# A change to a kernel

A Trainium2 kernel in Tile. Each change is traced through the code before it is run; then its result is given, and at the end why.

## The inputs

From the reference program:

~~~python
D_MODEL = 1024
BATCH = 1
SEQ = 1024
DEPTH = 1
CHUNK = 64
Q_BLOCK = 128
MIX = D_MODEL
W_LRU = MIX // 2
LRU_BLOCKS = 8
LRU_BW = W_LRU // LRU_BLOCKS
LRU_C = 8.0
CONV_A = 4
SB_HEADS = 4
SB_DH = MIX // 4 // SB_HEADS
SB_W = SB_HEADS * SB_DH
DF_HEADS = 4
DF_DV = MIX // 4 // DF_HEADS
DF_DQK = DF_DV // 2
DF_W = DF_HEADS * DF_DV
D_FF = ((8 * D_MODEL // 3 + 255) // 256) * 256
CONV_FF = 3
EPS = 1e-6
IN_SIZES = [W_LRU, W_LRU, SB_W, SB_W, SB_W, DF_W, DF_W, DF_W]
P_IN = sum(IN_SIZES)
kernel_name = 'hybrid_rglru_stickbreak_diffattn_convffn'
_drawn_inputs = setup_inputs
def setup_inputs(seed: int = 0) -> dict:
    key = jax.random.key(seed)
    ks = jax.random.split(key, 24)
    f32 = jnp.float32
    def nrm(k, shape, fan_in):
        return jax.random.normal(k, shape, f32) * (fan_in ** -0.5)
    def gain(k, shape):
        return 1.0 + 0.02 * jax.random.normal(k, shape, f32)
    def small(k, shape):
        return 0.01 * jax.random.normal(k, shape, f32)
    a_c = jax.random.uniform(ks[8], (DEPTH, W_LRU), f32, minval=0.9, maxval=0.999)
    a_base = a_c ** (1.0 / LRU_C)
    return {
        'x': jax.random.normal(ks[0], (BATCH, SEQ, D_MODEL), f32),
        'norm1_g': gain(ks[1], (DEPTH, D_MODEL)),
        'w_in': nrm(ks[2], (DEPTH, D_MODEL, P_IN), D_MODEL),
        'conv_a_w': nrm(ks[3], (DEPTH, CONV_A, W_LRU), CONV_A),
        'conv_a_b': small(ks[4], (DEPTH, W_LRU)),
        'w_rgate': nrm(ks[5], (DEPTH, LRU_BLOCKS, LRU_BW, LRU_BW), LRU_BW),
        'b_rgate': small(ks[6], (DEPTH, W_LRU)),
        'w_igate': nrm(ks[7], (DEPTH, LRU_BLOCKS, LRU_BW, LRU_BW), LRU_BW),
        'b_igate': small(ks[9], (DEPTH, W_LRU)),
        'lru_lambda': jnp.log(a_base) - jnp.log1p(-a_base),
        'lam_q1': 0.1 * jax.random.normal(ks[10], (DEPTH, DF_DQK), f32),
        'lam_k1': 0.1 * jax.random.normal(ks[11], (DEPTH, DF_DQK), f32),
        'lam_q2': 0.1 * jax.random.normal(ks[12], (DEPTH, DF_DQK), f32),
        'lam_k2': 0.1 * jax.random.normal(ks[13], (DEPTH, DF_DQK), f32),
        'subln_g': gain(ks[14], (DEPTH, DF_DV)),
        'w_out': nrm(ks[15], (DEPTH, MIX, D_MODEL), MIX),
        'norm2_g': gain(ks[16], (DEPTH, D_MODEL)),
        'w_ff_up': nrm(ks[17], (DEPTH, D_MODEL, 2 * D_FF), D_MODEL),
        'conv_ff_w': nrm(ks[18], (DEPTH, CONV_FF, 2 * D_FF), CONV_FF),
        'conv_ff_b': small(ks[19], (DEPTH, 2 * D_FF)),
        'w_ff_down': nrm(ks[20], (DEPTH, D_FF, D_MODEL), D_FF),
        'final_g': gain(ks[21], (D_MODEL,)),
    }
def setup_inputs(seed=0):
    import zlib
    import numpy as np
    out = dict(_drawn_inputs(seed))
    spreads = {}
    factors = {'norm1_g': 2.986,
     'b_rgate': 31.432,
     'b_igate': 30.299,
     'lam_q2': 200.0,
     'subln_g': 26.122,
     'norm2_g': 4.36,
     'conv_ff_b': 23.028,
     'final_g': 20.753,
     'conv_a_b': 3.01}
    for name, (base, spread) in spreads.items():
        noise = np.random.default_rng([zlib.crc32(name.encode()), seed]).standard_normal(out[name].shape)
        drawn = base * np.exp(spread * noise) if base else spread * noise
        out[name] = __import__('jax').numpy.asarray(drawn.astype(out[name].dtype))
    for name, factor in factors.items():
        out[name] = (out[name] * factor).astype(out[name].dtype)
    return out
~~~

## The kernel

This version passes the check below.

~~~python
from contextlib import ExitStack
import concourse.bass as bass
import concourse.tile as tile
from concourse import bass_utils, mybir
from concourse.masks import make_identity
from concourse._compat import with_exitstack
F32 = mybir.dt.float32
F32R = mybir.dt.float32r
I32 = mybir.dt.int32
AF = mybir.ActivationFunctionType
ALU = mybir.AluOpType
PSUM = bass.MemoryType.PSUM
DRAM = bass.MemoryType.DRAM
P = 128
S = 1024
D = 1024
KT = D // P
HALF = 512
EPS = 1e-6
D_FF = 2816
NF = D_FF // P
LRU_C = 8.0
DF_SCALE = 32.0 ** -0.5
SB_SCALE = 64.0 ** -0.5
SLOPES = [2.0 ** (-2.0 * (h + 1)) for h in range(4)]
NEG = -1.0e30
LAM_INIT = 0.8 - 0.6 * 1.0
FILL_0 = 8.0
FILL_D = 2.6
FILL_S = 2.6
@with_exitstack
def hybrid_trunk(ctx: ExitStack, tc: tile.TileContext, x, norm1_g, w_in, conv_a_w, conv_a_b,
                 w_rgate, b_rgate, w_igate, b_igate, lru_lambda, lam_q1, lam_k1, lam_q2, lam_k2,
                 subln_g, w_out, norm2_g, w_ff_up, conv_ff_w, conv_ff_b, w_ff_down, final_g, out):
    nc = tc.nc
    V, A, G, T = nc.vector, nc.scalar, nc.gpsimd, nc.tensor
    const = ctx.enter_context(tc.tile_pool(name="const", bufs=1))
    small = ctx.enter_context(tc.tile_pool(name="small", bufs=4))
    big = ctx.enter_context(tc.tile_pool(name="big", bufs=6))
    wst = ctx.enter_context(tc.tile_pool(name="wst", bufs=2))
    dram = ctx.enter_context(tc.tile_pool(name="dram", bufs=1, space=DRAM))
    ps2 = ctx.enter_context(tc.tile_pool(name="ps2", bufs=2, space=PSUM))
    bc = ExitStack()
    ps1 = bc.enter_context(tc.tile_pool(name="ps1", bufs=1, space=PSUM))
    def b16(name, shape=(P, 8, HALF)):
        return big.tile(list(shape), F32R, tag="b16", name=name)
    def two_banks(name):
        return ps2.tile([P, S], F32, tag="two", name=name)
    def bank_t(name):
        return ps1.tile([P, HALF], F32, tag="tp", name=name, bufs=2)
    jobs = []
    job_no = {}
    dma_done = [0]
    split_done = [0]
    parts = {}
    raws = {}
    def add_cols(name, w2d, c0):
        job_no[name] = len(jobs)
        jobs.append((name, w2d[:, c0:c0 + P].rearrange("(k p) c -> p k c", p=P), True, None))
    def add_row(name, w2d, k, dst=None):
        job_no[name] = len(jobs)
        jobs.append((name, w2d[k * P:(k + 1) * P, :], False, dst))
    def load_to(n):
        while dma_done[0] < min(n, len(jobs)):
            name, src, cols, _ = jobs[dma_done[0]]
            shape = [P, 8, P] if cols else [P, D]
            raw = wst.tile(shape, F32, tag="wraw", name=f"raw_{name}")
            nc.sync.dma_start(raw, src)
            raws[dma_done[0]] = raw
            dma_done[0] += 1
    def split_to(n):
        load_to(n)
        while split_done[0] < min(n, len(jobs)):
            i = split_done[0]
            name, src, cols, dst = jobs[i]
            shape = [P, 8, P] if cols else [P, D]
            if dst is None:
                hi = wst.tile(shape, F32R, tag="whi", name=f"hi_{name}")
                lo = wst.tile(shape, F32R, tag="wlo", name=f"lo_{name}")
            else:
                hi, lo = dst()
            raw = raws.pop(i)
            A.copy(hi, raw)
            V.tensor_tensor(lo, raw, hi, ALU.subtract)
            parts[name] = (hi, lo)
            split_done[0] += 1
    def weights(name):
        n = job_no[name]
        split_to(n + 1)
        load_to(n + 2)
        return parts.pop(name)
    def ahead(name, more=1):
        n = job_no[name]
        split_to(n + 1 + more)
        load_to(n + 3)
    FT = {}
    for p in range(2):
        FT[f"dk{p}"], FT[f"dq{p}"], FT[f"dv{p}"] = 2048 + P * p, 1792 + P * p, 2304 + P * p
        FT[f"sk{p}"], FT[f"sq{p}"], FT[f"sv{p}"] = 1280 + P * p, 1024 + P * p, 1536 + P * p
    for c in range(4):
        FT[f"xa{c}"], FT[f"ya{c}"] = P * c, 512 + P * c
    first = ["xa0", "ya0", "dk0", "dq0", "dv0"]
    later = ["dk1", "dq1", "dv1", "xa1", "sk0", "sq0", "sv0", "ya1", "sk1", "sq1", "sv1", "xa2",
             "ya2", "xa3", "ya3"]
    for nm in first + later:
        add_cols(nm, w_in[0], FT[nm])
    STREAM = [6, 0, 1, 7]
    KEEP = [4, 2, 3, 5]
    kept = {}
    keep_dst = {}
    for grp in range(4):
        for kt in STREAM:
            add_row(f"wo{grp}_{kt}", w_out[0], kt)
        if grp == 0:
            for kt in KEEP:
                add_row(f"wo{grp}_{kt}", w_out[0], kt, lambda kt=kt: keep_dst["f"](kt))
    NG = NF // 2
    dws = {}
    def down_dst(f):
        g, q = f // 2, f % 2
        if q == 0:
            dws[g] = b16(f"dw_{g}", (P, 2, 2, D))
        return dws[g][:, q, 0, :], dws[g][:, q, 1, :]
    for g in range(NG + 1):
        if g < NG:
            for f in (2 * g, 2 * g + 1):
                add_cols(f"u{f}", w_ff_up[0], f * P)
                add_cols(f"u{NF + f}", w_ff_up[0], (NF + f) * P)
        if g > 0:
            for f in (2 * g - 2, 2 * g - 1):
                add_row(f"wd{f}", w_ff_down[0], f, lambda f=f: down_dst(f))
    ident = const.tile([P, P], F32, name="ident")
    make_identity(nc, ident)
    zero = const.tile([P, P], F32, name="zero")
    bones = const.tile([P, P], F32, name="bones")
    pcol = const.tile([P, 32], F32, name="pcol")
    fcol = const.tile([P, 4 * 44], F32, name="fcol")
    gsub = const.tile([P, 1], F32, name="gsub")
    nlam = const.tile([P, 1], F32, name="nlam")
    spc = const.tile([P, 8], F32, name="spc")
    dfs = const.tile([P, 2], F32, name="dfs")
    caw = lambda k, c: pcol[:, 4 * k + c:4 * k + c + 1]
    cab = lambda c: pcol[:, 16 + c:17 + c]
    brg = lambda c: pcol[:, 20 + c:21 + c]
    big_b = lambda c: pcol[:, 24 + c:25 + c]
    ffw = lambda k, f: fcol[:, 44 * k + f:44 * k + f + 1]
    ffb = lambda f: fcol[:, 132 + f:133 + f]
    def rsqrt_col(ss, scale):
        v = small.tile([P, 1], F32, tag="rv", name="rv")
        y = small.tile([P, 1], F32, tag="ry", name="ry")
        q = small.tile([P, 1], F32, tag="rq", name="rq")
        V.tensor_scalar(v, ss, scale, EPS, ALU.mult, ALU.add)
        A.activation(y, v, AF.Sqrt)
        V.reciprocal(y, y)
        V.scalar_tensor_tensor(q, y, y, v, ALU.mult, ALU.mult)
        V.tensor_scalar(q, q, -0.5, 1.5, ALU.mult, ALU.add)
        V.tensor_tensor(y, y, q, ALU.mult)
        return y
    def transpose_split(hn, hh, hl, t):
        q = (t % 4) * P
        for j in range(2):
            ps = bank_t(f"tp_{t}_{j}").rearrange("p (a b) -> p a b", a=4)
            for k in range(4):
                T.transpose(out=ps[:, k, :], in_=hn[:, (4 * j + k) * P:(4 * j + k + 1) * P], identity=ident)
            h = hh[:, 4 * j:4 * j + 4, q:q + P]
            A.copy(h, ps)
            V.tensor_tensor(hl[:, 4 * j:4 * j + 4, q:q + P], ps, h, ALU.subtract)
    def normed(xt, gb, hn, t):
        ss = small.tile([P, 1], F32, tag="ss", name="ss")
        A.activation(hn, xt, AF.Square, accum_out=ss)
        r = rsqrt_col(ss, 1.0 / D)
        V.scalar_tensor_tensor(hn, xt, r, gb, ALU.mult, ALU.mult)
    qk_dram = {}
    mix_dram = {}
    att_stack = ExitStack()
    att = att_stack.enter_context(tc.tile_pool(name="att", bufs=1))
    def at4(name):
        return att.tile([P, S + 8], F32, tag="at", name=name, bufs=5)
    def lr(name):
        return att.tile([P, S + 8], F32, tag="lr", name=name, bufs=5)
    def c2(name, dt=F32R):
        return att.tile([P, HALF], dt, tag="c2", name=name, bufs=8)
    gb1 = att.tile([P, S], F32, tag="o", name="gb1")
    xts = []
    for t in range(8):
        xt = (lr if t < 5 else at4)(f"x1_{t}")[:, 0:D]
        nc.sync.dma_start(xt, x[0, t * P:(t + 1) * P, :])
        if t == 0:
            nc.sync.dma_start(gb1, norm1_g.broadcast_to([P, D]))
        if t == 2:
            load_to(2)
        xts.append(xt)
    hTh = [b16("hTh0"), b16("hTh1")]
    hTl = [b16("hTl0"), b16("hTl1")]
    def mm3(ps, hi, lo, k, h, cs):
        T.matmul(ps, lhsT=hi[:, k, :], rhs=hTh[h][:, k, cs], start=(k == 0), stop=False)
        T.matmul(ps, lhsT=hi[:, k, :], rhs=hTl[h][:, k, cs], start=False, stop=False)
        T.matmul(ps, lhsT=lo[:, k, :], rhs=hTh[h][:, k, cs], start=False, stop=(k == KT - 1))
    def setup():
        G.memset(zero, 0.0)
        G.memset(bones, 0.0)
        G.memset(bones[0:64, 0:64], 1.0)
        G.memset(bones[64:128, 64:128], 1.0)
        for h in range(4):
            G.memset(dfs[64 * (h % 2):64 * (h % 2) + 64, h // 2:h // 2 + 1], DF_SCALE / SLOPES[h])
        prow = c2("prow", F32)[0:32, 0:P]
        r0 = 0
        for t, n in ((conv_a_w, 16), (conv_a_b, 4), (b_rgate, 4), (b_igate, 4), (lru_lambda, 4)):
            flat = t.rearrange("a b c -> (a b c)") if len(t.shape) == 3 else t.rearrange("a b -> (a b)")
            nc.sync.dma_start(prow[r0:r0 + n, :], flat.rearrange("(r p) -> r p", p=P))
            r0 += n
        pt = bank_t("pt")
        T.transpose(out=pt[:, 0:32], in_=prow, identity=ident[0:32, 0:32])
        V.tensor_copy(pcol, pt[:, 0:32])
        for hh in range(2):
            nc.sync.dma_start(gsub[64 * hh:64 * hh + 64, :], subln_g.rearrange("a d -> d a"))
        V.tensor_scalar(gsub, gsub, 1.0 - LAM_INIT, None, ALU.mult)
        wk = c2("wk", F32)
        lq = wk[:, 0:128].rearrange("p (a b) -> p a b", a=4)
        for j, t in enumerate((lam_q1, lam_k1, lam_q2, lam_k2)):
            nc.sync.dma_start(lq[:, j, :], t.broadcast_to([P, 32]))
        lprod = wk[:, 128:192].rearrange("p (a b) -> p a b", a=2)
        ls = wk[:, 192:194]
        V.tensor_tensor(lprod, lq[:, 0::2, :], lq[:, 1::2, :], ALU.mult)
        V.tensor_reduce(ls, lprod, mybir.AxisListType.X, ALU.add)
        A.activation(ls, ls, AF.Exp)
        V.tensor_tensor(nlam, ls[:, 1:2], ls[:, 0:1], ALU.subtract)
        V.tensor_scalar(nlam, nlam, -LAM_INIT, None, ALU.add)
        lam = pcol[:, 28:32]
        nl, ab, z, z2, po = (wk[:, 200 + 8 * j:204 + 8 * j] for j in range(5))
        V.tensor_scalar(nl, lam, -1.0, None, ALU.mult)
        V.tensor_tensor(ab, lam, nl, ALU.min)
        A.activation(ab, ab, AF.Exp)
        V.tensor_scalar(z, ab, 2.0, None, ALU.add)
        V.reciprocal(z, z)
        V.tensor_tensor(z, z, ab, ALU.mult)
        V.tensor_tensor(z2, z, z, ALU.mult)
        V.memset(po, 1.0 / 15.0)
        for n in (13, 11, 9, 7, 5, 3, 1):
            V.tensor_tensor(po, po, z2, ALU.mult)
            V.tensor_scalar(po, po, 1.0 / n, None, ALU.add)
        V.tensor_tensor(po, po, z, ALU.mult)
        V.tensor_scalar(po, po, 2.0, None, ALU.mult)
        V.tensor_scalar(nl, nl, 0.0, None, ALU.max)
        V.tensor_tensor(po, po, nl, ALU.add)
        V.tensor_scalar(spc[:, 0:4], po, -LRU_C, None, ALU.mult)
        V.tensor_scalar(spc[:, 4:8], po, LRU_C, None, ALU.mult)
    def setup_ff():
        cfw = conv_ff_w.rearrange("a b (r p) -> (a b r) p", p=P)
        cfb = conv_ff_b.rearrange("a (r p) -> (a r) p", p=P)
        for j in range(2):
            frow = c2(f"frow{j}", F32)[0:88, 0:P]
            if j == 0:
                nc.sync.dma_start(frow, cfw[0:88])
            else:
                nc.sync.dma_start(frow[0:44], cfw[88:132])
                nc.sync.dma_start(frow[44:88], cfb)
            pf = bank_t(f"pf{j}")
            T.transpose(out=pf[:, 0:88], in_=frow, identity=ident[0:88, 0:88])
            V.tensor_copy(fcol[:, 88 * j:88 * j + 88], pf[:, 0:88])
    tab = att.tile([P, S], F32, name="tab")
    def setup_tab():
        tabi = at4("tabi")[:, 0:S].bitcast(I32)
        G.iota(tabi, pattern=[[-1, S]], base=896, channel_multiplier=1)
        V.tensor_copy(tab, tabi)
        V.scalar_tensor_tensor(tab, tab, -1.0, tab, ALU.mult, ALU.min)
        G.memset(tab[0:64, S - 64:S], NEG)
    def spill(key, n, scale):
        feats = P // n
        dt = dram.tile([n, 2, feats, S], F32, name=f"d_{key}")
        qk_dram[key] = dt
        def consume(h, ps):
            cs = slice(h * HALF, (h + 1) * HALF)
            hi = c2(f"sh_{key}_{h}")
            lo = c2(f"sl_{key}_{h}")
            src = ps
            if scale is not None:
                src = c2(f"sf_{key}_{h}", F32)
                A.activation(src, ps, AF.Identity, scale=scale)
            A.copy(hi, src)
            V.tensor_tensor(lo, src, hi, ALU.subtract)
            nc.sync.dma_start(dt[:, 0, :, cs], hi.bitcast(F32))
            nc.sync.dma_start(dt[:, 1, :, cs], lo.bitcast(F32))
        return consume
    vts = {}
    def values(key):
        def consume(h, ps):
            if h == 0:
                vts[key] = att.tile([P, 8, 2, 2, 64], F32R, tag="vt", name=f"v_{key}", bufs=2)
            vt = vts[key]
            sf = c2(f"vf_{key}_{h}", F32)
            A.copy(sf, ps)
            tp = bank_t(f"vp_{key}_{h}")
            tpv = tp.rearrange("p (a b c) -> p a b c", a=4, b=2)
            for tb in range(4):
                T.transpose(out=tp[:, tb * P:(tb + 1) * P], in_=sf[:, tb * P:(tb + 1) * P], identity=ident)
            hi = vt[:, 4 * h:4 * h + 4, :, 0, :]
            A.copy(hi, tpv)
            V.tensor_tensor(vt[:, 4 * h:4 * h + 4, :, 1, :], tpv, hi, ALU.subtract)
        return consume
    lru = {}
    def branch_x(c):
        def consume(h, ps):
            if h == 0:
                lru[c] = {"xa": lr(f"xa_{c}")}
                G.memset(lru[c]["xa"][:, 0:3], 0.0)
            A.copy(lru[c]["xa"][:, 3 + h * HALF:3 + (h + 1) * HALF], ps)
            if h == 1:
                recur_gates(c)
        return consume
    def branch_y(c):
        def consume(h, ps):
            if h == 0:
                lru[c]["ya"] = lr(f"ya_{c}")
            A.copy(lru[c]["ya"][:, h * HALF:(h + 1) * HALF], ps)
            if h == 1:
                recur_scan(c)
        return consume
    def recur_gates(c):
        st = lru[c]
        xa = st["xa"]
        xc = lr(f"xc_{c}")[:, 0:S]
        A.activation(xc, xa[:, 3:3 + S], AF.Identity, bias=cab(c), scale=caw(3, c))
        for k in (2, 1, 0):
            V.scalar_tensor_tensor(xc, xa[:, k:k + S], caw(k, c), xc, ALU.mult, ALU.add)
        wg = []
        for nm, w in (("r", w_rgate), ("i", w_igate)):
            raw = c2(f"g{nm}_{c}", F32)
            G.memset(raw[:, 0:P], 0.0)
            for b in range(2):
                nc.sync.dma_start(raw[64 * b:64 * b + 64, 64 * b:64 * b + 64], w[0, 2 * c + b])
            gh = att.tile([P, P], F32R, tag="gw", name=f"gh{nm}_{c}", bufs=4)
            gl = att.tile([P, P], F32R, tag="gw", name=f"gl{nm}_{c}", bufs=4)
            V.tensor_copy(gh, raw[:, 0:P])
            V.tensor_tensor(gl, raw[:, 0:P], gh, ALU.subtract)
            wg.append((gh, gl))
        st["r"] = lr(f"r_{c}")[:, 0:S]
        st["i"] = lr(f"i_{c}")[:, 0:S]
        for h in range(2):
            cs = slice(h * HALF, (h + 1) * HALF)
            xh = c2(f"xh_{c}_{h}")
            xl = c2(f"xl_{c}_{h}")
            A.copy(xh, xc[:, cs])
            V.tensor_tensor(xl, xc[:, cs], xh, ALU.subtract)
            for nm, (gh, gl), b in (("r", wg[0], brg(c)), ("i", wg[1], big_b(c))):
                gp = bank_t(f"gp{nm}_{c}_{h}")
                T.matmul(gp, lhsT=gh, rhs=xh, start=True, stop=False)
                T.matmul(gp, lhsT=gh, rhs=xl, start=False, stop=False)
                T.matmul(gp, lhsT=gl, rhs=xh, start=False, stop=True)
                A.activation(st[nm][:, cs], gp, AF.Sigmoid, bias=b)
        V.tensor_tensor(st["i"], st["i"], xc, ALU.mult)
    def recur_scan(c):
        st = lru[c]
        r, i, ya = st["r"], st["i"], st["ya"][:, 0:S]
        a = lr(f"a_{c}")[:, 0:S]
        th = lr(f"th_{c}")[:, 0:S]
        A.activation(a, r, AF.Exp, scale=spc[:, c:c + 1])
        A.activation(th, r, AF.Tanh, scale=spc[:, 4 + c:5 + c])
        V.tensor_tensor(r, a, a, ALU.mult)
        V.scalar_tensor_tensor(th, r, 1.0, th, ALU.add, ALU.mult)
        A.activation(th, th, AF.Sqrt)
        A.activation(ya, ya, AF.Gelu_apprx_tanh)
        V.tensor_tensor(i, i, th, ALU.mult)
        V.tensor_tensor_scan(th, a, i, 0.0, ALU.mult, ALU.add)
        V.tensor_tensor(th, th, ya, ALU.mult)
        store_mixed(c, th, f"a{c}")
        lru.pop(c)
    def store_mixed(kt, o, name):
        md = dram.tile([2, P, S], F32, name=f"m_{kt}")
        mix_dram[kt] = md
        for h in range(2):
            cs = slice(h * HALF, (h + 1) * HALF)
            hi = c2(f"mh_{name}_{h}")
            lo = c2(f"ml_{name}_{h}")
            A.copy(hi, o[:, cs])
            V.tensor_tensor(lo, o[:, cs], hi, ALU.subtract)
            nc.sync.dma_start(md[0, :, cs], hi.bitcast(F32))
            nc.sync.dma_start(md[1, :, cs], lo.bitcast(F32))
    consumers = {}
    for p in range(2):
        consumers[f"dk{p}"] = spill(f"dk{p}", 4, None)
        consumers[f"dq{p}"] = spill(f"dq{p}", 4, dfs[:, p:p + 1])
        consumers[f"dv{p}"] = values(f"dv{p}")
        consumers[f"sk{p}"] = spill(f"sk{p}", 2, None)
        consumers[f"sq{p}"] = spill(f"sq{p}", 2, None)
        consumers[f"sv{p}"] = values(f"sv{p}")
    for c in range(4):
        consumers[f"xa{c}"] = branch_x(c)
        consumers[f"ya{c}"] = branch_y(c)
    def project(name, early=False):
        hi, lo = weights(name)
        for h in range(2):
            if early:
                ps = two_banks(f"pj_{name}_{h}")[:, 0:HALF]
            else:
                ps = ps1.tile([P, HALF], F32, tag="pj", name=f"pj_{name}_{h}")
            for k in range(KT):
                mm3(ps, hi, lo, k, h, slice(0, HALF))
                if h == 0 and k == 5:
                    ahead(name)
                if k == KT - 1:
                    consumers[name](h, ps)
                yield
    done = set(first)
    def all_projections():
        for nm in later:
            yield from project(nm)
            done.add(nm)
    filler = all_projections()
    debt = [0.0]
    PIECE = 0.65
    def fill(us):
        debt[0] += us
        while debt[0] > 0:
            debt[0] -= PIECE
            if next(filler, "end") == "end":
                debt[0] = 0.0
                return
    def need(*names):
        while not all(n in done for n in names):
            next(filler)
    q0 = {}
    hn1 = {}
    def norm1(t):
        hn1[t] = at4(f"hn1_{t}")[:, 0:D]
        normed(xts[t], gb1, hn1[t], t)
    norm1(0)
    for tp in range(4):
        for t in (2 * tp, 2 * tp + 1):
            if t < 7:
                norm1(t + 1)
            transpose_split(hn1[t], hTh[t // 4], hTl[t // 4], t)
        if tp == 0:
            w0 = weights(first[0])
            ahead(first[0])
            w1 = weights(first[1])
            q0 = {first[0]: (w0, two_banks("pq0")), first[1]: (w1, two_banks("pq1"))}
        for nm in first[:2]:
            (hi, lo), ps = q0[nm]
            for k in range(KT):
                mm3(ps[:, tp * 256:(tp + 1) * 256], hi, lo, k, tp // 2,
                    slice((tp % 2) * 256, (tp % 2) * 256 + 256))
    setup()
    setup_tab()
    ahead(first[1])
    consumers[first[0]](0, q0[first[0]][1][:, 0:HALF])
    consumers[first[0]](1, q0[first[0]][1][:, HALF:S])
    consumers[first[1]](0, q0[first[1]][1][:, 0:HALF])
    consumers[first[1]](1, q0[first[1]][1][:, HALF:S])
    for nm in first[2:]:
        for _ in project(nm, early=True):
            pass
    setup_ff()
    def scores(ps, W, mms):
        Wr = (W + 255) // 256 * 256
        for c0 in range(0, Wr, 512):
            n = min(512, Wr - c0)
            for m, (l, r) in enumerate(mms):
                T.matmul(ps[:, c0:c0 + n], lhsT=l, rhs=r[:, c0:c0 + n], start=(m == 0), stop=(m == len(mms) - 1))
    stacks = {}
    def load_stack(kind, h):
        p, hh = h // 2, h % 2
        st = b16(f"st_{kind}{h}", (P, 4, S))
        stacks[kind, h] = st
        dqt, dkt = qk_dram[f"{kind}q{p}"], qk_dram[f"{kind}k{p}"]
        if kind == "d":
            for sub in range(2):
                e = 2 * hh + sub
                nc.sync.dma_start(st[:, 2 * sub, :].bitcast(F32),
                                  dqt[e:e + 1].rearrange("a h p t -> a (h p) t").broadcast_to([2, 64, S]))
                for hl in range(2):
                    nc.sync.dma_start(st[64 * hl:64 * hl + 64, 2 * sub + 1, :].bitcast(F32),
                                      dkt[e:e + 1, hl].broadcast_to([2, 32, S]))
        else:
            nc.sync.dma_start(st[:, 0, :].bitcast(F32), dqt[hh:hh + 1].rearrange("a h p t -> (a h p) t"))
            for hl in range(2):
                nc.sync.dma_start(st[:, 1 + hl, :].bitcast(F32), dkt[hh:hh + 1, hl].broadcast_to([2, 64, S]))
    def part_a(kind, h, i):
        W = P * (i + 1)
        st = stacks[kind, h]
        if kind == "d":
            mx = small.tile([P, 2], F32, tag="mx", name=f"mx_{h}_{i}")
            sm = small.tile([P, 2], F32, tag="sm", name=f"sm_{h}_{i}")
            es = []
            for sub in range(2):
                ps = two_banks(f"sd_{h}_{i}_{sub}")
                scores(ps, W, [(st[:, 2 * sub, i * P:(i + 1) * P], st[:, 2 * sub + 1, :])])
                e = at4(f"e_{h}_{i}_{sub}")
                V.tensor_tensor_reduce(e[:, 0:W], ps[:, 0:W], tab[:, S - W:S], SLOPES[h], 3.0 * NEG,
                                       ALU.add, ALU.max, mx[:, sub:sub + 1])
                V.tensor_scalar(mx[:, sub:sub + 1], mx[:, sub:sub + 1], -1.0, None, ALU.mult)
                A.activation(e[:, 0:W], e[:, 0:W], AF.Exp, bias=mx[:, sub:sub + 1], accum_out=sm[:, sub:sub + 1])
                es.append(e)
            return es, sm
        ps = two_banks(f"ss_{h}_{i}")
        q = st[:, 0, i * P:(i + 1) * P]
        scores(ps, W, [(q, st[:, 1, :]), (q, st[:, 2, :])])
        gam = at4(f"gam_{h}_{i}")
        bet = at4(f"bet_{h}_{i}")
        A.activation(gam[:, 0:W], ps[:, 0:W], AF.Sigmoid, scale=-SB_SCALE)
        A.activation(bet[:, 0:W], ps[:, 0:W], AF.Sigmoid, scale=SB_SCALE)
        for t, fv in ((gam, 1.0), (bet, 0.0)):
            G.affine_select(out=t[:, W - P:W], in_=t[:, W - P:W], pattern=[[-1, P]],
                            compare_op=ALU.is_ge, fill=fv, base=-1, channel_multiplier=1)
        G.memset(gam[:, W:W + 1], 1.0)
        return gam, bet
    def part_b(kind, h, i, held):
        W = P * (i + 1)
        if kind == "d":
            es, sm = held
            V.reciprocal(sm, sm)
            V.tensor_tensor(sm[:, 1:2], sm[:, 1:2], nlam, ALU.mult)
            V.tensor_scalar(es[1][:, 0:W], es[1][:, 0:W], sm[:, 1:2], None, ALU.mult)
            V.scalar_tensor_tensor(es[0][:, 0:W], es[0][:, 0:W], sm[:, 0:1], es[1][:, 0:W], ALU.mult, ALU.add)
            return es[0]
        gam, bet = held
        V.tensor_tensor_scan(gam[:, 0:W][:, ::-1], gam[:, 0:W][:, ::-1], gam[:, 0:W][:, ::-1],
                             1.0, ALU.mult, ALU.bypass)
        V.tensor_tensor(bet[:, 0:W], bet[:, 0:W], gam[:, 1:W + 1], ALU.mult)
        return bet
    def weighted(ptiles, vt, hh, j, o, name):
        av = ps1.tile([P, 256], F32, tag="av", name=f"av_{name}")
        held = None
        def gather(c, hi, lo):
            for kb in range(2):
                vv = vt[:, 2 * c + kb, hh, :, :].rearrange("p a b -> p (a b)")
                T.matmul(av, lhsT=vv, rhs=hi[:, kb, :], start=(c == 0 and kb == 0), stop=False)
                T.matmul(av, lhsT=vv, rhs=lo[:, kb, :], start=False, stop=(c == j and kb == 1))
        for c in range(j + 1):
            tp = bank_t(f"pt_{name}_{c}").rearrange("p (a b c) -> p a b c", a=2, b=2)
            for kb in range(2):
                for qi in range(2):
                    src = zero if (c == j and kb == 1 and qi == 0) else \
                        ptiles[qi][:, (2 * c + kb) * P:(2 * c + kb + 1) * P]
                    T.transpose(out=tp[:, kb, qi, :], in_=src, identity=ident)
            hi = c2(f"ph_{name}_{c}").rearrange("p (a b) -> p a b", a=2)
            lo = c2(f"pl_{name}_{c}").rearrange("p (a b) -> p a b", a=2)
            tpv = tp.rearrange("p a b c -> p a (b c)")
            A.copy(hi, tpv)
            V.tensor_tensor(lo, tpv, hi, ALU.subtract)
            if held is not None:
                gather(*held)
            held = (c, hi, lo)
            yield
        yield
        gather(*held)
        mine = slice(64 * hh, 64 * hh + 64)
        other = slice(64 - 64 * hh, 128 - 64 * hh)
        sh = c2(f"sh_{name}", F32)
        A.copy(sh[mine, 0:256], av[other])
        V.tensor_tensor(o[mine, 256 * j:256 * j + 256], av[mine], sh[mine, 0:256], ALU.add)
    def sub_norm(p, o):
        for c in range(2):
            cs = slice(c * HALF, (c + 1) * HALF)
            sq = c2(f"sq_{p}_{c}", F32)
            A.activation(sq, o[:, cs], AF.Square)
            ps = bank_t(f"ssq_{p}_{c}")
            T.matmul(ps, lhsT=bones, rhs=sq, start=True, stop=True)
            v = c2(f"nv_{p}_{c}", F32)
            y = c2(f"ny_{p}_{c}", F32)
            V.tensor_scalar(v, ps, 1.0 / 64, EPS, ALU.mult, ALU.add)
            A.activation(y, v, AF.Ln)
            A.activation(y, y, AF.Exp, scale=-0.5)
            V.tensor_tensor(sq, y, y, ALU.mult)
            V.tensor_tensor(sq, sq, v, ALU.mult)
            V.tensor_scalar(sq, sq, -0.5, 1.5, ALU.mult, ALU.add)
            V.tensor_tensor(y, y, sq, ALU.mult)
            V.scalar_tensor_tensor(o[:, cs], o[:, cs], gsub, y, ALU.mult, ALU.mult)
        store_mixed(6 + p, o, f"d{p}")
    heads = [("d", h) for h in range(4)] + [("s", h) for h in range(4)]
    tiles = [(kind, h, i) for kind, h in heads for i in range(8)]
    outs = {}
    mixed = {}
    def finish(kind, h, j):
        p = h // 2
        if (kind, h) == ("s", 3):
            cs = slice(256 * j, 256 * j + 256)
            if j % 2 == 0:
                mixed[j // 2] = (b16(f"mh{j // 2}"), b16(f"ml{j // 2}"))
            mh, ml = mixed[j // 2]
            ms = slice((j % 2) * 256, (j % 2) * 256 + 256)
            A.copy(mh[:, 5, ms], outs[kind, p][:, cs])
            V.tensor_tensor(ml[:, 5, ms], outs[kind, p][:, cs], mh[:, 5, ms], ALU.subtract)
        elif j == 3 and h % 2 == 1:
            if kind == "d":
                sub_norm(p, outs[kind, p])
            else:
                store_mixed(4 + p, outs[kind, p], f"s{p}")
    def steps(gen, n):
        for _ in range(n):
            if next(gen, "end") == "end":
                return
    load_stack("d", 0)
    load_stack("d", 1)
    held = {}
    probs = {}
    pending = None
    RATE = {"d": FILL_D, "s": FILL_S}
    fill(FILL_0)
    held[0] = part_a(*tiles[0])
    for n, (kind, h, i) in enumerate(tiles):
        p, hh, j = h // 2, h % 2, i // 2
        r = RATE[kind] * (0.5 + 0.5 * (i + 1) / 4.5)
        if i == 0:
            if hh == 0:
                outs[kind, p] = None
        fill(0.35 * r)
        if pending is not None:
            gen, fin_args, nst = pending
            steps(gen, (nst + 1) // 2 if i % 2 == 0 else 99)
            if i % 2 == 1:
                finish(*fin_args)
                pending = None
        if n + 1 < len(tiles):
            k2, h2, i2 = tiles[n + 1]
            if i2 == 0:
                need(f"{k2}k{h2 // 2}", f"{k2}q{h2 // 2}", f"{k2}v{h2 // 2}")
                if (k2, h2) not in stacks:
                    load_stack(k2, h2)
            if i2 == 4:
                hn_ = heads.index((k2, h2)) + 1
                if hn_ < 8 and heads[hn_] not in stacks:
                    k3, h3 = heads[hn_]
                    need(f"{k3}k{h3 // 2}", f"{k3}q{h3 // 2}")
                    load_stack(k3, h3)
        fill(0.3 * r)
        probs[i % 2] = part_b(kind, h, i, held.pop(n))
        if n + 1 < len(tiles):
            held[n + 1] = part_a(*tiles[n + 1])
        fill(0.35 * r)
        if i % 2 == 1:
            if outs[kind, p] is None:
                outs[kind, p] = att.tile([P, S], F32, tag="o", name=f"o_{kind}{p}")
            pending = (weighted([probs[0], probs[1]], vts[f"{kind}v{p}"], hh, j, outs[kind, p], f"{kind}{h}_{j}"),
                       (kind, h, j), j + 2)
    while next(filler, "end") != "end":
        pass
    gen, fin_args, _ = pending
    steps(gen, 99)
    finish(*fin_args)
    for h in range(2):
        mh, ml = mixed[h]
        cs = slice(h * HALF, (h + 1) * HALF)
        for kt in STREAM + KEEP[:-1]:
            nc.sync.dma_start(mh[:, kt, :].bitcast(F32), mix_dram[kt][0, :, cs])
            nc.sync.dma_start(ml[:, kt, :].bitcast(F32), mix_dram[kt][1, :, cs])
    att_stack.close()
    fin = ctx.enter_context(tc.tile_pool(name="fin", bufs=1))
    acc = [fin.tile([P, D], F32, name=f"acc_{t}") for t in range(8)]
    tmp_stack = ExitStack()
    tmp = tmp_stack.enter_context(tc.tile_pool(name="tmpc", bufs=1))
    keep_dst["f"] = lambda kt: (tmp.tile([P, D], F32R, name=f"kh_{kt}"), tmp.tile([P, D], F32R, name=f"kl_{kt}"))
    gb2 = tmp.tile([P, D], F32, name="gb2")
    nc.sync.dma_start(gb2, norm2_g.broadcast_to([P, D]))
    for t in range(8):
        nc.sync.dma_start(acc[t], x[0, t * P:(t + 1) * P, :])
    h2h, h2l = [None, None], [None, None]
    hns = {}
    def norm2(t):
        hn = tmp.tile([P, D], F32, tag="hn", name=f"hn2_{t}", bufs=2)
        normed(acc[t], gb2, hn, t)
        hns[t] = hn
    def norm2_t(t):
        if t % 4 == 0:
            h2h[t // 4], h2l[t // 4] = b16(f"h2h{t // 4}"), b16(f"h2l{t // 4}")
        transpose_split(hns.pop(t), h2h[t // 4], h2l[t // 4], t)
    for grp in range(4):
        toks = (2 * grp, 2 * grp + 1)
        pss = {t: two_banks(f"oc_{t}") for t in toks}
        for ki, kt in enumerate(STREAM + KEEP):
            if kt in kept:
                hi, lo = kept[kt]
            else:
                nm = f"wo{grp}_{kt}"
                hi, lo = weights(nm)
                ahead(nm)
                if kt in KEEP:
                    kept[kt] = (hi, lo)
            for t in toks:
                mh, ml = mixed[t // 4]
                tsl = slice((t % 4) * P, (t % 4 + 1) * P)
                for n in range(2):
                    ns = slice(n * HALF, (n + 1) * HALF)
                    T.matmul(pss[t][:, ns], lhsT=mh[:, kt, tsl], rhs=hi[:, ns], start=(ki == 0), stop=False)
                    T.matmul(pss[t][:, ns], lhsT=mh[:, kt, tsl], rhs=lo[:, ns], start=False, stop=False)
                    T.matmul(pss[t][:, ns], lhsT=ml[:, kt, tsl], rhs=hi[:, ns], start=False, stop=(ki == 7))
            if ki == 3 and grp > 0:
                for t in (2 * grp - 2, 2 * grp - 1):
                    norm2_t(t)
        for t in toks:
            V.tensor_tensor(acc[t], acc[t], pss[t], ALU.add)
            norm2(t)
    def up_half(ps, hi, lo, h):
        for k in range(KT):
            hs = slice(h * HALF, (h + 1) * HALF)
            T.matmul(ps[:, hs], lhsT=hi[:, k, :], rhs=h2h[h][:, k, :], start=(k == 0), stop=False)
            T.matmul(ps[:, hs], lhsT=hi[:, k, :], rhs=h2l[h][:, k, :], start=False, stop=False)
            T.matmul(ps[:, hs], lhsT=lo[:, k, :], rhs=h2h[h][:, k, :], start=False, stop=(k == KT - 1))
    wa = weights("u0")
    pa = two_banks("up_0")
    up_half(pa, *wa, 0)
    ahead("u0")
    wb = weights(f"u{NF}")
    pb_ = two_banks(f"up_{NF}")
    up_half(pb_, *wb, 0)
    for t in (6, 7):
        norm2_t(t)
    up_half(pa, *wa, 1)
    up_half(pb_, *wb, 1)
    ahead(f"u{NF}")
    tmp_stack.close()
    bc.close()
    ff = ctx.enter_context(tc.tile_pool(name="ff", bufs=1))
    psd = ctx.enter_context(tc.tile_pool(name="psd", bufs=2, space=PSUM))
    early = {0: pa, NF: pb_}
    def up(f):
        if f in early:
            ps = early.pop(f)
        else:
            hi, lo = weights(f"u{f}")
            ps = two_banks(f"up_{f}")
            up_half(ps, hi, lo, 0)
            ahead(f"u{f}", 2 if (f >= NF and f % 2 == 1 and f > NF + 1) else 1)
            up_half(ps, hi, lo, 1)
        cv = ff.tile([P, S], F32, tag="cv", name=f"cv_{f}", bufs=4)
        A.activation(cv, ps, AF.Identity, bias=ffb(f), scale=ffw(2, f))
        for k in (1, 0):
            d = 2 - k
            V.scalar_tensor_tensor(cv[:, d:], ps[:, 0:S - d], ffw(k, f), cv[:, d:], ALU.mult, ALU.add)
        return cv
    def gated(f):
        ga = up(f)
        A.activation(ga, ga, AF.Silu)
        va = up(NF + f)
        V.tensor_tensor(va, va, ga, ALU.mult)
        gh = ff.tile([P, S], F32R, tag="g", name=f"gh_{f}", bufs=6)
        gl = ff.tile([P, S], F32R, tag="g", name=f"gl_{f}", bufs=6)
        A.copy(gh, va)
        V.tensor_tensor(gl, va, gh, ALU.subtract)
        return gh, gl
    gfin = ff.tile([P, D], F32, name="gfin")
    nc.sync.dma_start(gfin, final_g.rearrange("(a d) -> a d", a=1).broadcast_to([P, D]))
    def down(g, gs, last):
        for q in range(2):
            weights(f"wd{2 * g + q}")
        dw = dws.pop(g)
        for t in range(8):
            ts_ = slice(t * P, (t + 1) * P)
            ps = psd.tile([P, D], F32, tag="dn", name=f"dn_{g}_{t}")
            for n in range(2):
                ns = slice(n * HALF, (n + 1) * HALF)
                for q in range(2):
                    gh, gl = gs[q]
                    T.matmul(ps[:, ns], lhsT=gh[:, ts_], rhs=dw[:, q, 0, ns], start=(q == 0), stop=False)
                    T.matmul(ps[:, ns], lhsT=gh[:, ts_], rhs=dw[:, q, 1, ns], start=False, stop=False)
                    T.matmul(ps[:, ns], lhsT=gl[:, ts_], rhs=dw[:, q, 0, ns], start=False, stop=(q == 1))
            V.tensor_tensor(acc[t], acc[t], ps, ALU.add)
            if t == 4 and not last:
                ahead(f"wd{2 * g + 1}")
            if last:
                ss = small.tile([P, 1], F32, tag="ss", name="ss")
                o = ff.tile([P, D], F32, tag="cv", name=f"o_{t}", bufs=4)
                A.activation(o, acc[t], AF.Square, accum_out=ss)
                r = rsqrt_col(ss, 1.0 / D)
                V.scalar_tensor_tensor(o, acc[t], r, gfin, ALU.mult, ALU.mult)
                nc.sync.dma_start(out[0, t * P:(t + 1) * P, :], o)
    prev = None
    for g in range(NG):
        gs = [gated(f) for f in (2 * g, 2 * g + 1)]
        if prev is not None:
            down(*prev, False)
        prev = (g, gs)
    down(*prev, True)
_INS = ['x', 'norm1_g', 'w_in', 'conv_a_w', 'conv_a_b', 'w_rgate', 'b_rgate', 'w_igate', 'b_igate',
        'lru_lambda', 'lam_q1', 'lam_k1', 'lam_q2', 'lam_k2', 'subln_g', 'w_out', 'norm2_g',
        'w_ff_up', 'conv_ff_w', 'conv_ff_b', 'w_ff_down', 'final_g']
_OUTS = [((1, 1024, 1024), 'float32')]
def kernel(**inputs):
    import numpy as _np
    import concourse.bacc as _bacc
    import concourse.tile as _tile
    from concourse import mybir as _mybir
    from concourse.bass_utils import run_bass_kernel_spmd as _run
    nc = _bacc.Bacc("TRN2", target_bir_lowering=False, num_devices=1)
    arrays, args = {}, []
    for name in _INS:
        a = _np.ascontiguousarray(inputs[name])
        arrays[f"in_{name}_dram"] = a
        args.append(nc.dram_tensor(f"in_{name}_dram", a.shape, _mybir.dt.from_np(a.dtype), kind="ExternalInput").ap())
    for i, (shape, dtype) in enumerate(_OUTS):
        dt = _mybir.dt.from_np(_np.dtype(dtype))
        args.append(nc.dram_tensor(f"out_{i}_dram", shape, dt, kind="ExternalOutput").ap())
    with _tile.TileContext(nc) as tc:
        hybrid_trunk(tc, *args)
    r = _run(nc, [arrays], core_ids=[0])
    return r.results[0]["out_0_dram"]
~~~

## The check

Each version is built for the chip and then run in the instruction-level simulator with its race detector on. The run must end, and the outputs must be finite and agree with the reference within bounds. A version can fail by a data race, a semaphore race, a deadlock, NaN or inf, wrong values, a read of memory that it has not written, or a refusal by the build. The simulator fills memory that was never written with NaN and refuses most reads of bytes that still belong to an earlier tile. Tile gives a tile its slot at its first write; tiles of one tag take their slots in the order in which the code first writes them, while other ready work may be reordered; a deadlock over slots is found when the kernel is built.

## Change 1, to the kernel above

~~~diff
--- before.py
+++ after.py
@@ -25,6 +25,7 @@
 SLOPES = [2.0 ** (-2.0 * (h + 1)) for h in range(4)]
 NEG = -1.0e30
 LAM_INIT = 0.8 - 0.6 * 1.0
+RSQRT_SEED = 0x5F3759DF
 FILL_0 = 8.0
 FILL_D = 2.6
 FILL_S = 2.6
@@ -100,7 +101,7 @@
     for c in range(4):
         FT[f"xa{c}"], FT[f"ya{c}"] = P * c, 512 + P * c
     first = ["xa0", "ya0", "dk0", "dq0", "dv0"]
-    later = ["dk1", "dq1", "dv1", "xa1", "sk0", "sq0", "sv0", "ya1", "sk1", "sq1", "sv1", "xa2",
+    later = ["dk1", "dq1", "dv1", "sk0", "sq0", "sv0", "xa1", "ya1", "sk1", "sq1", "sv1", "xa2",
              "ya2", "xa3", "ya3"]
     for nm in first + later:
         add_cols(nm, w_in[0], FT[nm])
@@ -155,6 +156,19 @@
         V.scalar_tensor_tensor(q, y, y, v, ALU.mult, ALU.mult)
         V.tensor_scalar(q, q, -0.5, 1.5, ALU.mult, ALU.add)
         V.tensor_tensor(y, y, q, ALU.mult)
+        return y
+    def rsqrt_bits(ss, n, scale):
+        v = small.tile([P, n], F32, tag="bv", name="bv", bufs=2)
+        y = small.tile([P, n], F32, tag="by", name="by", bufs=2)
+        q = small.tile([P, n], F32, tag="bq", name="bq", bufs=2)
+        V.tensor_scalar(v, ss, scale, EPS, ALU.mult, ALU.add)
+        V.tensor_scalar(q.bitcast(I32), v.bitcast(I32), 1, None, ALU.logical_shift_right)
+        V.tensor_scalar(y.bitcast(I32), q.bitcast(I32), -1, RSQRT_SEED, ALU.mult, ALU.add)
+        for _ in range(3):
+            V.tensor_tensor(q, y, y, ALU.mult)
+            V.tensor_tensor(q, q, v, ALU.mult)
+            V.tensor_scalar(q, q, -0.5, 1.5, ALU.mult, ALU.add)
+            V.tensor_tensor(y, y, q, ALU.mult)
         return y
     def transpose_split(hn, hh, hl, t):
         q = (t % 4) * P
@@ -374,8 +388,8 @@
             lo = c2(f"ml_{name}_{h}")
             A.copy(hi, o[:, cs])
             V.tensor_tensor(lo, o[:, cs], hi, ALU.subtract)
-            nc.sync.dma_start(md[0, :, cs], hi.bitcast(F32))
-            nc.sync.dma_start(md[1, :, cs], lo.bitcast(F32))
+            nc.gpsimd.dma_start(md[0, :, cs], hi.bitcast(F32))
+            nc.gpsimd.dma_start(md[1, :, cs], lo.bitcast(F32))
     consumers = {}
     for p in range(2):
         consumers[f"dk{p}"] = spill(f"dk{p}", 4, None)
@@ -418,7 +432,8 @@
                 return
     def need(*names):
         while not all(n in done for n in names):
-            next(filler)
+            if next(filler, "end") == "end":
+                return
     q0 = {}
     hn1 = {}
     def norm1(t):
@@ -475,7 +490,7 @@
             nc.sync.dma_start(st[:, 0, :].bitcast(F32), dqt[hh:hh + 1].rearrange("a h p t -> (a h p) t"))
             for hl in range(2):
                 nc.sync.dma_start(st[:, 1 + hl, :].bitcast(F32), dkt[hh:hh + 1, hl].broadcast_to([2, 64, S]))
-    def part_a(kind, h, i):
+    def part_a(kind, h, i, n):
         W = P * (i + 1)
         st = stacks[kind, h]
         if kind == "d":
@@ -491,7 +506,10 @@
                 V.tensor_scalar(mx[:, sub:sub + 1], mx[:, sub:sub + 1], -1.0, None, ALU.mult)
                 A.activation(e[:, 0:W], e[:, 0:W], AF.Exp, bias=mx[:, sub:sub + 1], accum_out=sm[:, sub:sub + 1])
                 es.append(e)
-            return es, sm
+                if sub == 0:
+                    yield
+            held[n] = (es, sm)
+            return
         ps = two_banks(f"ss_{h}_{i}")
         q = st[:, 0, i * P:(i + 1) * P]
         scores(ps, W, [(q, st[:, 1, :]), (q, st[:, 2, :])])
@@ -503,7 +521,8 @@
             G.affine_select(out=t[:, W - P:W], in_=t[:, W - P:W], pattern=[[-1, P]],
                             compare_op=ALU.is_ge, fill=fv, base=-1, channel_multiplier=1)
         G.memset(gam[:, W:W + 1], 1.0)
-        return gam, bet
+        held[n] = (gam, bet)
+        yield
     def part_b(kind, h, i, held):
         W = P * (i + 1)
         if kind == "d":
@@ -550,67 +569,79 @@
         A.copy(sh[mine, 0:256], av[other])
         V.tensor_tensor(o[mine, 256 * j:256 * j + 256], av[mine], sh[mine, 0:256], ALU.add)
     def sub_norm(p, o):
+        ss = bank_t(f"ssq_{p}")
         for c in range(2):
             cs = slice(c * HALF, (c + 1) * HALF)
             sq = c2(f"sq_{p}_{c}", F32)
             A.activation(sq, o[:, cs], AF.Square)
-            ps = bank_t(f"ssq_{p}_{c}")
-            T.matmul(ps, lhsT=bones, rhs=sq, start=True, stop=True)
-            v = c2(f"nv_{p}_{c}", F32)
-            y = c2(f"ny_{p}_{c}", F32)
-            V.tensor_scalar(v, ps, 1.0 / 64, EPS, ALU.mult, ALU.add)
-            A.activation(y, v, AF.Ln)
-            A.activation(y, y, AF.Exp, scale=-0.5)
-            V.tensor_tensor(sq, y, y, ALU.mult)
-            V.tensor_tensor(sq, sq, v, ALU.mult)
-            V.tensor_scalar(sq, sq, -0.5, 1.5, ALU.mult, ALU.add)
-            V.tensor_tensor(y, y, sq, ALU.mult)
-            V.scalar_tensor_tensor(o[:, cs], o[:, cs], gsub, y, ALU.mult, ALU.mult)
+            for b in range(4):
+                q = 4 * c + b
+                T.matmul(ss[:, 2 * q:2 * q + 2], lhsT=sq[:, b * P:(b + 1) * P], rhs=bones[:, 0:65:64],
+                         start=True, stop=True)
+        y = rsqrt_bits(ss[:, 0:16], 16, 1.0 / 64)
+        yield
+        for c in range(2):
+            cs = slice(c * HALF, (c + 1) * HALF)
+            bc_ = c2(f"bc_{p}_{c}", F32)
+            V.tensor_copy(bc_.rearrange("p (q h d) -> p q h d", q=4, h=2),
+                          y[:, 8 * c:8 * c + 8].rearrange("p (q h) -> p q h", h=2).unsqueeze(3)
+                          .broadcast_to([P, 4, 2, 64]))
+            ps = bank_t(f"rb_{p}_{c}")
+            for b in range(4):
+                T.transpose(out=ps[:, b * P:(b + 1) * P], in_=bc_[:, b * P:(b + 1) * P], identity=ident)
+            V.scalar_tensor_tensor(o[:, cs], o[:, cs], gsub, ps, ALU.mult, ALU.mult)
+            yield
         store_mixed(6 + p, o, f"d{p}")
     heads = [("d", h) for h in range(4)] + [("s", h) for h in range(4)]
     tiles = [(kind, h, i) for kind, h in heads for i in range(8)]
     outs = {}
     mixed = {}
+    late = []
+    def load_mixed():
+        for g in range(2):
+            mixed[g] = (b16(f"mh{g}"), b16(f"ml{g}"))
+        for g in range(2):
+            for kt in STREAM + KEEP[:-1]:
+                if kt in mix_dram:
+                    load_mixed_tile(g, kt)
+                else:
+                    late.append(kt)
+    def load_mixed_tile(g, kt):
+        mh, ml = mixed[g]
+        cs = slice(g * HALF, (g + 1) * HALF)
+        nc.sync.dma_start(mh[:, kt, :].bitcast(F32), mix_dram[kt][0, :, cs])
+        nc.sync.dma_start(ml[:, kt, :].bitcast(F32), mix_dram[kt][1, :, cs])
     def finish(kind, h, j):
         p = h // 2
         if (kind, h) == ("s", 3):
             cs = slice(256 * j, 256 * j + 256)
-            if j % 2 == 0:
-                mixed[j // 2] = (b16(f"mh{j // 2}"), b16(f"ml{j // 2}"))
             mh, ml = mixed[j // 2]
             ms = slice((j % 2) * 256, (j % 2) * 256 + 256)
             A.copy(mh[:, 5, ms], outs[kind, p][:, cs])
             V.tensor_tensor(ml[:, 5, ms], outs[kind, p][:, cs], mh[:, 5, ms], ALU.subtract)
         elif j == 3 and h % 2 == 1:
             if kind == "d":
-                sub_norm(p, outs[kind, p])
+                extra.append(sub_norm(p, outs[kind, p]))
             else:
                 store_mixed(4 + p, outs[kind, p], f"s{p}")
-    def steps(gen, n):
-        for _ in range(n):
-            if next(gen, "end") == "end":
-                return
     load_stack("d", 0)
     load_stack("d", 1)
     held = {}
     probs = {}
     pending = None
-    RATE = {"d": FILL_D, "s": FILL_S}
+    extra = []
+    def drain(gen):
+        for _ in gen:
+            pass
+    def tile_a(n):
+        if n >= len(tiles):
+            return
+        kind, h, i = tiles[n]
+        yield from part_a(kind, h, i, n)
     fill(FILL_0)
-    held[0] = part_a(*tiles[0])
+    drain(tile_a(0))
     for n, (kind, h, i) in enumerate(tiles):
         p, hh, j = h // 2, h % 2, i // 2
-        r = RATE[kind] * (0.5 + 0.5 * (i + 1) / 4.5)
-        if i == 0:
-            if hh == 0:
-                outs[kind, p] = None
-        fill(0.35 * r)
-        if pending is not None:
-            gen, fin_args, nst = pending
-            steps(gen, (nst + 1) // 2 if i % 2 == 0 else 99)
-            if i % 2 == 1:
-                finish(*fin_args)
-                pending = None
         if n + 1 < len(tiles):
             k2, h2, i2 = tiles[n + 1]
             if i2 == 0:
@@ -623,12 +654,38 @@
                     k3, h3 = heads[hn_]
                     need(f"{k3}k{h3 // 2}", f"{k3}q{h3 // 2}")
                     load_stack(k3, h3)
-        fill(0.3 * r)
-        probs[i % 2] = part_b(kind, h, i, held.pop(n))
-        if n + 1 < len(tiles):
-            held[n + 1] = part_a(*tiles[n + 1])
-        fill(0.35 * r)
+        if (kind, h, i) == ("s", 3, 2):
+            need(*later)
+            load_mixed()
+        if i == 0 and hh == 0:
+            outs[kind, p] = None
+        pieces = []
+        if pending is not None:
+            gen, fin_args, nst = pending
+            if i % 2 == 0:
+                pieces += [gen] * ((nst + 1) // 2)
+            else:
+                pieces += [gen] * (nst // 2 + 1)
+        if extra:
+            pieces = [extra[0]] * 4 + pieces
+        nxt = tile_a(n + 1)
+        sched = []
+        k = len(pieces)
+        sched += pieces[:k // 2] + ["b"] + [nxt] + pieces[k // 2:] + [nxt, nxt]
+        r = (FILL_D if kind == "d" else FILL_S) * (0.5 + 0.5 * (i + 1) / 4.5) / len(sched)
+        for pc_ in sched:
+            if pc_ == "b":
+                probs[i % 2] = part_b(kind, h, i, held.pop(n))
+            elif next(pc_, "end") == "end":
+                if extra and pc_ is extra[0]:
+                    extra.pop(0)
+                continue
+            fill(r)
         if i % 2 == 1:
+            if pending is not None:
+                gen, fin_args, _ = pending
+                drain(gen)
+                finish(*fin_args)
             if outs[kind, p] is None:
                 outs[kind, p] = att.tile([P, S], F32, tag="o", name=f"o_{kind}{p}")
             pending = (weighted([probs[0], probs[1]], vts[f"{kind}v{p}"], hh, j, outs[kind, p], f"{kind}{h}_{j}"),
@@ -636,14 +693,12 @@
     while next(filler, "end") != "end":
         pass
     gen, fin_args, _ = pending
-    steps(gen, 99)
+    drain(gen)
     finish(*fin_args)
-    for h in range(2):
-        mh, ml = mixed[h]
-        cs = slice(h * HALF, (h + 1) * HALF)
+    for g in range(2):
         for kt in STREAM + KEEP[:-1]:
-            nc.sync.dma_start(mh[:, kt, :].bitcast(F32), mix_dram[kt][0, :, cs])
-            nc.sync.dma_start(ml[:, kt, :].bitcast(F32), mix_dram[kt][1, :, cs])
+            if kt in late:
+                load_mixed_tile(g, kt)
     att_stack.close()
     fin = ctx.enter_context(tc.tile_pool(name="fin", bufs=1))
     acc = [fin.tile([P, D], F32, name=f"acc_{t}") for t in range(8)]
@@ -652,8 +707,6 @@
     keep_dst["f"] = lambda kt: (tmp.tile([P, D], F32R, name=f"kh_{kt}"), tmp.tile([P, D], F32R, name=f"kl_{kt}"))
     gb2 = tmp.tile([P, D], F32, name="gb2")
     nc.sync.dma_start(gb2, norm2_g.broadcast_to([P, D]))
-    for t in range(8):
-        nc.sync.dma_start(acc[t], x[0, t * P:(t + 1) * P, :])
     h2h, h2l = [None, None], [None, None]
     hns = {}
     def norm2(t):
@@ -684,6 +737,9 @@
                     T.matmul(pss[t][:, ns], lhsT=mh[:, kt, tsl], rhs=hi[:, ns], start=(ki == 0), stop=False)
                     T.matmul(pss[t][:, ns], lhsT=mh[:, kt, tsl], rhs=lo[:, ns], start=False, stop=False)
                     T.matmul(pss[t][:, ns], lhsT=ml[:, kt, tsl], rhs=hi[:, ns], start=False, stop=(ki == 7))
+            if ki == 1:
+                for t in toks:
+                    nc.sync.dma_start(acc[t], x[0, t * P:(t + 1) * P, :])
             if ki == 3 and grp > 0:
                 for t in (2 * grp - 2, 2 * grp - 1):
                     norm2_t(t)
~~~

### Trace

1. The hunks in order.
- `RSQRT_SEED`: a constant.
- `later`: `xa1` moves behind `sv0`; this touches the job order and tags `lr`, `vt`, `c2`.
- `rsqrt_bits`: new `small` tags `bv`, `by`, `bq`, bufs=2, and integer VectorE ops.
- `store_mixed`: its DMAs move from `nc.sync` to `nc.gpsimd`.
- `need`: returns when the filler ends.
- `part_a`: becomes a generator that sets `held[n]`; tags `at`, `two`.
- `sub_norm`: rewritten as a generator; tags `tp` and `c2`, tile `o`.
- `load_mixed`, `load_mixed_tile`, `finish`: four `b16` tiles made earlier.
- Main loop: pieces interleaved through `sched`.
- Tail: only `late` tiles are loaded.
- `acc[t]` loads move into the group loop at `ki == 1`.

2. Job order. `for nm in first + later: add_cols(...)` builds jobs from the same list that `all_projections` walks, so weights stay in step. Does the earlier `sv0` starve tag `vt` (bufs=2)? Slots hold dv0 and dv1; sv0's first write needs dv0 released, and dv0's last reader is the gather of (d,1,j=3), which completes at d2, i=1. The sv0 consume at h=0 falls at piece 5*16+8 = 88. `FILL_0` gives 8/0.65, about 13 pieces. A head's budget is at most 2.6*8 = 20.8 us, 32 pieces, so two heads give at most 77 and the two first tiles of d2 a few more: 2.6*(0.61+0.72)/0.65 is about 5, so 82. That is under 88, and it is an upper bound, since ended pieces `continue` past `fill(r)`. Forced `need`s before then ask only for dk1, dq1, dv1 (48 pieces). The order holds.

3. sv1 needs dv1's slot, whose last reader finishes at s0, i=1. The h=0 consume of sv1 is piece 10*16+8 = 168; four heads plus 13 plus 5 are about 146 at most. Its forced `need` is at s1, i=7. Closed.

4. `lr` (bufs=5): xa1, xc, r, i, then ya1, a, th. After `V.tensor_tensor(st["i"], st["i"], xc, ALU.mult)` xa and xc are released, leaving r, i, ya, a, th = 5. Having xa1 directly before ya1 changes nothing.

5. `rsqrt_bits`. v is a mean square plus EPS, so positive. The shift acts on int32 bits; the Trainium skill's page on DVE scalar operands and raw-bit mode says logical shifts are exact on the 32-bit lane. The next line multiplies by -1 and adds the seed with arithmetic ops, which run in fp32 and are inexact past 2^24. Is the seed ruined? Values near 1.06e9 round to steps of 64, about 64 ulps of y, or 1e-5 relative. The seed already errs by 3%; three Newton steps take 3.4e-2 to about 1.7e-3, 5e-6, then fp32 rounding. Each step is y*(1.5-0.5*y*y*v), written correctly. All of q is written before it is read. Closed.

6. `sub_norm` shapes. `T.matmul(ss[:, 2*q:2*q+2], lhsT=sq[:, b*P:(b+1)*P], rhs=bones[:, 0:65:64])`: column 0 of bones is ones on partitions 0-63, column 64 ones on 64-127. The output is [128 tokens, 2], the sum per head. Eight `start=True` matmuls share a bank: the PSUM page of the Trainium skill says that clears bits, not data, and none accumulates, so earlier columns survive. q runs 0..7, so columns 0:16 are all written before `ss[:, 0:16]` is read. `bc_` takes y[token, 8c+2q+h] over 64 d values: 4*2*64 = 512 columns, all filled. Transposing each block gives ps[feature, token], scaling o by head and token. One PSUM input and SBUF scalar `gsub`: legal.

7. Scheduling of `sub_norm`. It is appended at i=1 and run at i=2 as `[extra[0]] * 4`. Nexts: statistics, c=0, c=1, then `store_mixed` and the end, four in all; the fourth pops it. Tag `o` has one slot: o_d1 is first written by the last step of the (d,2,0) generator, at i=3 (one step at i=2, two at i=3). The old o's last reads at i=2 precede it. For o_s0 the same holds at s0.

8. `at`, bufs=5, is the sharp count. For d, at odd i the start has A0, A1 (pending), P0, e0, e1 = 5. `part_b` frees e1, 4; the first `nxt` takes one, 5. The second `nxt` stands behind all remaining pieces, so A0 and A1 are gone. At even i: 4, minus 1, plus 1, plus 1 = 5.

9. For s the first `nxt` takes gam and bet together. At odd i: A0, A1, P0, gam, bet; `part_b` frees gam, 4; two more would be 6 unless A0/A1 have been fully transposed. Steps needed are j+1. Before `nxt`: even gives (j+3)//2, odd gives k//2 with k=(j+2)//2+1. j=0: 1+1 for 1. j=1: 2+1 for 2. j=2: 2+1 = 3 for 3. j=3: 3+1 = 4 for 4. The transposes are all traced ahead, so both slots are released and the total is 4. At even i: 4-1+2 = 5. It fits, exactly in the j=2 and j=3 cases.

10. Generator length: `weighted` yields j+2 times and ends on next j+3; even plus odd pieces give nst+1 = j+3, and `drain` is a safe repeat. `held[n+1]` is set on the second `nxt` for d and the first for s, always before the next "b". `extra` exists before `finish` first runs.

11. `c2` (bufs=8): `need` now runs before the pieces, so up to two held hi/lo tiles stay live during a burst. The filler's largest live set is around four to six, whose readers are traced at once; no waiter precedes its releaser. `tp` tiles are consumed within the piece that writes them. The open accumulation in `av` has its own bank, so the statistics matmuls do not clear it.

12. `load_mixed` at (s,3,2). `need(*later)` finishes the filler, and its last `done.add` happens before "end" is returned, so hTh/hTl have no later readers. Four `b16` tiles plus st_s3 make 5 of 6. mix_dram keys: 6 and 7 from `sub_norm` (d2, s0), 0..3 from `recur_scan`, 4 at s2 i=1; all exist, so `late` is empty. kt 5 is filled by `finish` for s3, whose first call is at i=3, after `mixed` exists. The DRAM tiles' write by gpsimd and read by sync are ordered through Tile's dependencies. Neither side casts.

13. `acc[t]` is loaded at `ki == 1` for both toks of each group and first read in `V.tensor_tensor(acc[t], acc[t], pss[t], ...)` after the loop; groups cover 0..7.

14. Space, by bytes: big 98304, wst 24576, att 20640+20640+16384+4096+4096+2048+16384 = 84288, const about 2500, small about 770 plus 6*64 = 384 new. The sum is about 210800 against about 212,800. It fits.

15. No fault was found. The riskiest access is the pair of `at` tiles that `part_a` takes for s at odd i before the pending generator ends; `pieces[:k // 2]` places the last transposes ahead of it. A small doubt remains over the builder accepting `.unsqueeze(3)` and the integer immediates. The forecast is a pass.

Verdict before the run: it passes the check (chance of passing: 82 in 100).

### Result

The version passed the check.

## Why change 1 passed

A near version deadlocked:

~~~text
DeadlockException: Deadlock detected!
Tile o_d1_1844 (needed by I-1940, InstTensorTensor from kernel.py::570) is waiting for a slot of tag 'o' of pool 'att' (bufs=1); all of that tag's slots are held by o_d0_1047.
Tile hi_xa1_2423 (needed by I-2425, InstTensorCopy from kernel.py::84) is waiting for a slot of tag 'whi' of pool 'wst' (bufs=2); all of that tag's slots are held by hi_sq0_1769, hi_sv0_2147.
Tile raw_sk1_2639 (needed by I-2640, InstDMACopy from kernel.py::69) is waiting for a slot of tag 'wraw' of pool 'wst' (bufs=2); all of that tag's slots are held by raw_xa1_2151, raw_ya1_2427.
[cut]
~~~

From that version to this one:

~~~diff
--- before.py
+++ after.py
@@ -668,5 +668,5 @@
                 pieces += [gen] * (nst // 2 + 1)
         if extra:
-            pieces.append(extra[0])
+            pieces = [extra[0]] * 4 + pieces
         nxt = tile_a(n + 1)
         sched = []
~~~

Tag `o` has one slot in pool `att`, so o_d1 cannot be written until every reader of o_d0 has been issued ahead of that write. The readers are inside `sub_norm`, now a generator that needs four nexts: statistics, two halves of scaling, then `store_mixed`. `finish` appends it at tile (d,2,1). The (d,2,0) `weighted` generator gets one step at i=2 and two at i=3, and its third next writes o_d1.

`pieces = [extra[0]] * 4 + pieces` runs all four nexts at i=2, before that write. The near version had `pieces.append(extra[0])`: one next at i=2, and at i=3 the extra stood last in [gen, gen, extra]. Only one of four nexts preceded the o_d1 write; the c=0 and c=1 scalings and `store_mixed` still read o_d0. The message matches: o_d1, needed by I-1940, an InstTensorTensor at line 570 (the last add in `weighted`), waits while o_d0 holds the slot. The waits on `whi` and `wraw` are likely consequences. The rule, from the task's text and the message: a slot is taken at first write, in code order within a tag.

The same order holds at s0 for o_s0. For `at`, at odd i the `pieces[:k // 2]` split finishes the transposes before `part_a` takes two tiles.

The trace in hindsight. Step 7 decided it: four nexts at i=2, one step of `weighted` at i=2 and two at i=3, so the old `o` is last read before the new one is written; the near version's message names that very slot. Step 15 instead named the `at` pair as riskiest; its count in step 9 recounts correctly (3 steps for 3 at j=2, 4 for 4 at j=3). Step 11 rested on an estimate, "around four to six", for `c2`. The result settles step 15's doubt over `.unsqueeze(3)` and the integer immediates for the build and simulator, and shows that the estimate in step 11 hid no deadlock; behaviour on a chip is not run.

To carry over. When a block that reads a tile in a one-slot tag is turned into a generator, count its nexts and check that the last one is issued before the code that first writes the next tile of that tag.
